# A change to a kernel

A Trainium2 kernel in raw Bass. Each change is traced through the code before it is run; then its result is given, and at the end why.

## The inputs

From the reference program:

~~~python
D_MODEL = 2048
BATCH = 1
SEQ = 256
DEPTH = 1
CHUNK = 64
D_HGRN = D_MODEL // 2
HGRN_HEAD_DIM = 128
HGRN_HEADS = D_HGRN // HGRN_HEAD_DIM
D_POOL = D_MODEL - D_HGRN
POOL_WINDOWS = (2, 4, 8, 16)
N_POOL_GROUPS = len(POOL_WINDOWS)
POOL_GROUP_DIM = D_POOL // N_POOL_GROUPS
D_IN = 4 * D_HGRN + D_POOL
D_FF = 5632
RMS_EPS = 1e-6
kernel_name = "hymba_style_hgrn2_pool_macaron_block"
_drawn_inputs = setup_inputs
def setup_inputs(seed: int = 0) -> dict:
    key = jax.random.key(seed)
    ks = jax.random.split(key, 20)
    n = jax.random.normal
    def gain(k, d):
        return 1.0 + 0.02 * n(k, (DEPTH, d), jnp.float32)
    return {
        "x": n(ks[0], (BATCH, SEQ, D_MODEL), jnp.float32),
        "ffn1_pre_g": gain(ks[1], D_MODEL),
        "ffn1_w_gate": n(ks[2], (DEPTH, D_MODEL, D_FF), jnp.float32) * D_MODEL ** -0.5,
        "ffn1_w_up": n(ks[3], (DEPTH, D_MODEL, D_FF), jnp.float32) * D_MODEL ** -0.5,
        "ffn1_w_down": n(ks[4], (DEPTH, D_FF, D_MODEL), jnp.float32) * D_FF ** -0.5,
        "ffn1_post_g": gain(ks[5], D_MODEL),
        "mix_pre_g": gain(ks[6], D_MODEL),
        "w_in": n(ks[7], (DEPTH, D_MODEL, D_IN), jnp.float32) * D_MODEL ** -0.5,
        "hgrn_lb_logits": n(ks[8], (DEPTH + 1, D_HGRN), jnp.float32),
        "hgrn_g_norm": gain(ks[9], HGRN_HEAD_DIM),
        "w_pool": n(ks[10], (DEPTH, N_POOL_GROUPS, POOL_GROUP_DIM, POOL_GROUP_DIM), jnp.float32) * POOL_GROUP_DIM ** -0.5,
        "pool_scale": gain(ks[11], D_POOL),
        "w_out": n(ks[12], (DEPTH, D_MODEL, D_MODEL), jnp.float32) * D_MODEL ** -0.5,
        "mix_post_g": gain(ks[13], D_MODEL),
        "ffn2_pre_g": gain(ks[14], D_MODEL),
        "ffn2_w_gate": n(ks[15], (DEPTH, D_MODEL, D_FF), jnp.float32) * D_MODEL ** -0.5,
        "ffn2_w_up": n(ks[16], (DEPTH, D_MODEL, D_FF), jnp.float32) * D_MODEL ** -0.5,
        "ffn2_w_down": n(ks[17], (DEPTH, D_FF, D_MODEL), jnp.float32) * D_FF ** -0.5,
        "ffn2_post_g": gain(ks[18], D_MODEL),
    }
def setup_inputs(seed=0):
    import zlib
    import numpy as np
    out = dict(_drawn_inputs(seed))
    spreads = {}
    factors = {'ffn1_pre_g': 3.28,
     'ffn1_post_g': 4.731,
     'hgrn_g_norm': 24.148,
     'pool_scale': 18.369,
     'mix_post_g': 10.977,
     'ffn2_pre_g': 18.521,
     'ffn2_post_g': 35.168}
    for name, (base, spread) in spreads.items():
        noise = np.random.default_rng([zlib.crc32(name.encode()), seed]).standard_normal(out[name].shape)
        drawn = base * np.exp(spread * noise) if base else spread * noise
        out[name] = __import__('jax').numpy.asarray(drawn.astype(out[name].dtype))
    for name, factor in factors.items():
        out[name] = (out[name] * factor).astype(out[name].dtype)
    return out
~~~

## The kernel

This version passes the check below. Parts that the changes do not touch are left out, as marked.

~~~python
import concourse.bass as bass
from concourse import mybir
from concourse.alu_op_type import AluOpType as ALU
from contextlib import ExitStack
P = 128
SEQ, D, FF = 256, 2048, 5632
TOK = SEQ // P
KC = D // P
FC = FF // P
NT = 512
FTILES = FF // NT
DN = D // NT
DH = D // 2
HEADS = DH // P
INTILES = 5 * DH // NT
WINDOWS = (2, 4, 8, 16)
WMAX = max(WINDOWS)
# ... lines 18 to 25 stand in the diff
OUT = IN + 8 * INTILES
U2 = OUT + 2 * KC
D2 = U2 + 16 * FTILES
END = D2 + 2 * FC
G_FFN1, G_MIX, G_FFN2, LB0, LB1, PSC = 0, 16, 32, 48, 56, 64
VROWS = 72
VEARLY = G_MIX
TB = (4, 5, 6)
JUNK = 7
def build(nc, x_d, g1pre_d, w1g_d, w1u_d, w1d_d, g1post_d, mixpre_d, win_d, lb_d, gnorm_d,
# ... lines 36 to 40 left out
    AX = mybir.AxisListType
    K = 1024
    base = (nc.sbuf_base + 63) // 64 * 64
# ... lines 44 to 51 stand in the diff
    xT_lo = at("xT_lo", 168, [P, KC, SEQ], f32r)
    x = at("x", 184, [P, TOK, D])
    nat = at("nat", 200, [P, TOK, NT])
    ident = at("ident", 204, [P, P])
    vrow = at("vrow", 204.5, [P, P])
    vcol = at("vcol", 205, [P, VROWS])
    ss = at("ss", 205.5, [P, 6, TOK, DN])
    ms = at("ms", 205.75, [P, 6, TOK])
    rr = at("rr", 205.875, [P, 6, TOK])
    mhalf = at("mhalf", 206, [P, TOK * HEADS])
    lbt = at("lbt", 206.125, [P, 6, HEADS])
# ... lines 63 to 70 stand in the diff
    T = at("T", 64, [P, HEADS, SEQ])
    pooledT = at("pooledT", 64, [P, HEADS, SEQ])
# ... lines 73 to 80 left out
    S = at("S", 124, [P, HEADS, 3 * P])
# ... lines 82 to 84 left out
    with ExitStack() as ctx:
        ps = [ctx.enter_context(nc.psum_tensor(f"ps{i}", [P, NT], f32)) for i in range(8)]
        def sem(name):
            return ctx.enter_context(nc.semaphore(name))
        raw_in = [sem(f"raw_in{i}") for i in range(RAW)]
        hi_ready, lo_ready = sem("hi_ready"), sem("lo_ready")
        w_used = sem("w_used")
        x_in = [sem(f"x_in{i}") for i in range(DN)]
        vec_in, vrest_in, gain_in, mixw_in = sem("vec_in"), sem("vrest_in"), sem("gain_in"), sem("mixw_in")
        ident_ok, consts_ok = sem("ident_ok"), sem("consts_ok")
        vcol_tr, vcol_ok = sem("vcol_tr"), sem("vcol_ok")
        silu_ok, h_ok = sem("silu_ok"), sem("h_ok")
        h_tr, h_hi, h_lo = sem("h_tr"), sem("h_hi"), sem("h_lo")
        y_done, y_free, y_sq = sem("y_done"), sem("y_free"), sem("y_sq")
# ... lines 99 to 104 stand in the diff
        lev_ready, lev_done, s_last = sem("lev_ready"), sem("lev_done"), sem("s_last")
        o_done, o_sq, hms_ok, hr_ok, orn_ok = (sem(n) for n in ("o_done", "o_sq", "hms_ok", "hr_ok", "orn_ok"))
        pool_mm, pool_ev, wp_mm, yp_hi, yp_lo = (sem(n) for n in ("pool_mm", "pool_ev", "wp_mm", "yp_hi", "yp_lo"))
        yrec_ok, yr_tr, yr_hi, yr_lo = (sem(n) for n in ("yrec_ok", "yr_tr", "yr_hi", "yr_lo"))
        out_ok = sem("out_ok")
# ... lines 110 to 113 left out
        out_kc = list(range(KC // 2, KC)) + list(range(KC // 2))
        def flat(ap):
            return ap.rearrange("p a b -> p (a b)")
        @block.sync
# ... lines 118 to 125 stand in the diff
                for m, w in enumerate((wg, wu)):
                    rows = w[0].rearrange("(c p) f -> p c f", p=P)
# ... lines 128 to 135 left out
            def down(b, w, order):
                rows = w[0].rearrange("(c p) n -> p c n", p=P)
                for i in range(2):
                    for n in range(0, len(order), 2):
                        load(b + len(order) * i + n, rows[:, order[n]:order[n] + 2, 1024 * i:1024 * (i + 1)], 2)
# ... lines 141 to 153 left out
                    load(IN + 8 * t + 2 * q, rows[:, 4 * q:4 * q + 4, in_cols[t]:in_cols[t] + NT], 4)
            down(OUT, wout_d, out_kc)
# ... lines 156 to 165 stand in the diff
            def link(ins):
                count[0] += 1
                ins.then_inc(gp, 1)
                pool.wait_ge(gp, count[0])
            link(nc.gpsimd.memset(ident[:], 0.0))
# ... lines 171 to 193 stand in the diff
                    link(nc.gpsimd.memset(band[:, wi, t:t + 1], 1.0 / (t + 1)))
                for c0, n in ((0, SEQ), (SEQ, P)):
# ... lines 196 to 211 left out
                        link(ins)
            ins.then_inc(consts_ok, 1)
# ... lines 214 to 231 stand in the diff
            before = []
            def square(dst, src, signal):
                if before:
                    act.wait_ge(*before[-1])
                squares[signal] += 1
                before.append((signal, squares[signal]))
                nc.scalar.activation(ps[JUNK][:], src, ACT.Square, accum_out=dst).then_inc(signal, 1)
            def x_hi_part(step, g0, s):
                act.wait_ge(x_tr, 8 * step + s + 1)
                for c in range(2):
                    k = 2 * s + c
# ... lines 243 to 297 stand in the diff
            act.wait_ge(vcol_ok, 1)
            x_hi_part(0, G_FFN1, 0)
            x_hi_part(0, G_FFN1, 1)
            for g in range(AHEAD):
# ... lines 302 to 313 stand in the diff
                if 1 <= t <= 4 and h == 4:
                    act.wait_ge(in_tr, t)
                    dst, fn = (T, ACT.Sigmoid) if t <= 2 else (qP, ACT.Copy)
                    h0 = 4 * ((t - 1) % 2)
# ... lines 318 to 331 left out
                if p == 73:
                    act.wait_ge(pool_mm, 1)
                    for c in range(2):
                        nc.scalar.activation(flat(pooledT[:, 2 * c:2 * c + 2, :]), ps[4 + c][:],
                                             ACT.Copy).then_inc(pool_ev, 1)
                if p == 76:
                    act.wait_ge(wp_mm, 1)
                    for c in range(8):
                        ins = nc.scalar.activation(yT_hi[:, 8 + c, :], ps[4 + c // 2][:, SEQ * (c % 2):SEQ * (c % 2 + 1)],
                                                   ACT.Copy, scale=vcol[:, PSC + c:PSC + c + 1])
# ... lines 342 to 353 stand in the diff
                    c0 = 0 if t < 4 else NT * (t % 2)
                    for b in range(TOK):
                        nc.scalar.activation(dst[:, b, c0:c0 + NT], ps[2 * (t % 2) + b][:],
                                             ACT.Silu if t >= 8 else ACT.Copy,
                                             scale=rr[:, 2, b:b + 1]).then_inc(nat_ok, 1)
            for i in range(2):
                for h in range(KC):
                    if i == 0 and h in (0, 4):
                        act.wait_ge(yr_tr, h // 4 + 1)
# ... lines 363 to 375 stand in the diff
            V = nc.vector
            def link(ins):
                count[0] += 1
                ins.then_inc(dv, 1)
                dve.wait_ge(dv, count[0])
            def lo(g, j=0):
                if isinstance(j, int) and g + 16 * j >= END:
                    return
                dve.wait_ge(hi_ready, j * 16 + (g + 1))
                V.tensor_tensor(wlo[:, g % RING, :], raw[:, g // 2 % RAW, 1024 * (g % 2):1024 * (g % 2 + 1)],
                                whi[:, g % RING, :].bitcast(f32), ALU.subtract).then_inc(lo_ready, 1)
            def x_lo_part(step, g0, s):
                dve.wait_ge(x_hi, 8 * step + s + 1)
                for c in range(2):
                    k = 2 * s + c
                    ins = V.scalar_tensor_tensor(out=xT_lo[:, k, :], in0=ps[TB[s % 3]][:, c * SEQ:(c + 1) * SEQ],
# ... lines 392 to 401 stand in the diff
                    V.tensor_tensor(flat(hT_lo[:, bass.ds(j * 4 + 2 * c, 2), :]), ps[4 + c][:],
# ... lines 403 to 418 stand in the diff
                    V.scalar_tensor_tensor(out=nat[:, t, :], in0=ps[2 + t][:], scalar=rr[:, k, t:t + 1],
                                           in1=nat[:, t, :], op0=ALU.mult, op1=ALU.mult).then_inc(h_ok, 1)
            def up(b):
# ... lines 422 to 466 stand in the diff
            x_lo_part(0, G_FFN1, 0)
            x_lo_part(0, G_FFN1, 1)
            for g in range(AHEAD):
                lo(g)
# ... lines 471 to 477 stand in the diff
                m = LEVELS[li]
# ... lines 479 to 485 left out
            def next_level(li):
# ... lines 487 to 491 left out
                ins = V.tensor_tensor(k[:, :, 0, :], k[:, :, 0, :], whole[1], ALU.mult)
                if li < len(LEVELS) - 1:
# ... lines 494 to 500 stand in the diff
                    link(V.tensor_tensor(tmp, vcol[:, LB0:LB0 + 8], vcol[:, LB1:LB1 + 8], ALU.max))
                    V.tensor_tensor(l0, vcol[:, LB0:LB0 + 8], tmp, ALU.subtract)
                    V.tensor_tensor(l1, vcol[:, LB1:LB1 + 8], tmp, ALU.subtract).then_inc(lb_in, 1)
# ... lines 504 to 561 left out
                if p == 77:
                    for c in range(4):
                        dve.wait_ge(yp_hi, c + 1)
                        for q in range(2):
                            n = 2 * c + q
                            ins = V.scalar_tensor_tensor(out=yT_lo[:, 8 + n, :], in0=ps[4 + c][:, SEQ * q:SEQ * (q + 1)],
                                                         scalar=vcol[:, PSC + n:PSC + n + 1],
                                                         in1=yT_hi[:, 8 + n, :].bitcast(f32),
# ... lines 570 to 576 stand in the diff
            for i in range(2):
                for h in range(KC):
                    if i == 0 and h in (0, 4):
                        for c in range(2):
                            dve.wait_ge(yr_hi, h // 2 + c + 1)
# ... lines 582 to 594 stand in the diff
            def three(bank, a_hi, a_lo, s, c0, start, stop):
                mm(bank, a_hi, whi[:, s, c0:c0 + NT], start=start, stop=False)
                mm(bank, a_hi, wlo[:, s, c0:c0 + NT], start=False, stop=False)
                return mm(bank, a_lo, whi[:, s, c0:c0 + NT], start=False, stop=stop)
            def narrow_half(g, j, n, banks, wait=None):
                pe.wait_ge(lo_ready, j * 16 + (g + 1))
                for c in range(2):
                    k = 2 * n + c
                    for t in range(TOK):
# ... lines 604 to 652 stand in the diff
                        for t in range(TOK):
# ... lines 654 to 656 left out
                    if each or c:
                        ins.then_inc(signal, 1)
            def hidden(f, j):
                pe.wait_ge(h_ok, j * 2 + (2 * FTILES * f + 2))
                if not isinstance(j, int) or j:
# ... lines 662 to 708 stand in the diff
                if 1 <= t <= 4 and h == 2:
                    pe.wait_ge(nat_ok, 2 * t)
# ... lines 711 to 768 left out
                if p == 78:
# ... lines 770 to 787 stand in the diff
_OUTS = [((1, SEQ, D), "float32")]
# ... lines 789 to 805 left out
~~~

## The check

Each version is built for the chip and then run in the instruction-level simulator with its race detector on. The run must end, and the outputs must be finite and agree with the reference within bounds. A version can fail by a data race, a semaphore race, a deadlock, NaN or inf, wrong values, a read of memory that it has not written, or a refusal by the build. The simulator fills memory that was never written with NaN and refuses most reads of bytes that still belong to an earlier tile.

## Change 1, to the kernel above

~~~diff
--- before.py
+++ after.py
@@ -18,8 +18,10 @@
 EPS = 1e-6
 LEVELS = (1, 2, 4, 8, 16, 32, 64)
 RAW = 4
-RING = 4
-AHEAD = RING - 1
+RING = 2 * RAW
+AHEAD = 5
+SPLIT = 4
+UNITS = ((0, 0), (0, 1), (1, 0), (1, 1), (0, 2), (1, 2), (0, 3), (1, 3))
 U1 = 0
 D1 = U1 + 16 * FTILES
 IN = D1 + 2 * FC
@@ -44,8 +46,8 @@
     def at(name, kib, shape, dt=f32):
         return nc.alloc_sbuf_tensor_at(name, shape, dt, offset=base + int(kib * K))
     raw = at("raw", 0, [P, RAW, 2048])
+    wlo = at("wlo", 0, [P, RING, 1024], f32r)
     whi = at("whi", 32, [P, RING, 1024], f32r)
-    wlo = at("wlo", 48, [P, RING, 1024], f32r)
     hT_hi = at("hT_hi", 64, [P, FC, SEQ], f32r)
     hT_lo = at("hT_lo", 108, [P, FC, SEQ], f32r)
     xT_hi = at("xT_hi", 152, [P, KC, SEQ], f32r)
@@ -63,8 +65,10 @@
     hss = at("hss", 206.375, [P, TOK, HEADS])
     hms = at("hms", 206.5, [P, TOK, HEADS])
     hrr = at("hrr", 206.625, [P, TOK, HEADS])
-    yg = at("yg", 152, [P, DN, TOK, NT])
-    gpost = at("gpost", 168, [P, D])
+    yg = {(t, n): at(f"yg{t}{n}", kib, [P, NT]) for (t, n), kib in
+          zip(((0, 0), (0, 1), (0, 2), (1, 2), (0, 3), (1, 3), (1, 0), (1, 1)),
+              (152, 154, 160, 162, 164, 166, 200, 202))}
+    gpost = at("gpost", 176, [P, D])
     yT_hi = hT_hi
     yT_lo = hT_lo
     vrest = at("vrest", 64, [P, P])
@@ -99,6 +103,7 @@
         ms_ok, r_ok = sem("ms_ok"), sem("r_ok")
         xn_ok, x_sq = sem("xn_ok"), sem("x_sq")
         x_tr, x_hi, x_lo = sem("x_tr"), sem("x_hi"), sem("x_lo")
+        u_tr, u_hi, u_lo = sem("u_tr"), sem("u_hi"), sem("u_lo")
         dv, gp = sem("dv"), sem("gp")
         nat_ok, in_tr, in_ev, fk_ok = sem("nat_ok"), sem("in_tr"), sem("in_ev"), sem("fk_ok")
         lb_in, lb_exp = sem("lb_in"), sem("lb_exp")
@@ -118,8 +123,8 @@
         def _(sp):
             def load(first_half, src, chunks, j=0):
                 n = first_half // 2
-                if not (isinstance(j, int) and first_half + 16 * j < 2 * RAW):
-                    sp.wait_ge(lo_ready, j * 16 + (first_half - 2 * RAW + 2))
+                if not (isinstance(j, int) and first_half + 16 * j < RING):
+                    sp.wait_ge(w_used, j * 16 + (first_half - RING + 2))
                 dst = raw[:, n % RAW, :].rearrange("p (c f) -> p c f", c=chunks)
                 sp.dma_start(dst, src).then_inc(raw_in[n % RAW], 16)
             def up_tile(b, j, wg, wu):
@@ -156,10 +161,11 @@
             up(U2, w2g_d, w2u_d)
             down(D2, w2d_d, list(range(FC)))
             ov = out_d[0].rearrange("(t p) d -> p t d", p=P)
-            for n in range(DN):
-                sp.wait_ge(xn_ok, TOK * DN * 2 + TOK * (n + 1))
-                sp.dma_start(ov[:, :, n * NT:(n + 1) * NT], x[:, :, n * NT:(n + 1) * NT]).then_inc(out_ok, 16)
-            sp.wait_ge(out_ok, 16 * DN)
+            stores = [(0, 0, 2), (0, 2, 2)] + [(1, n, 1) for n in range(DN)]
+            for t, n, w in stores:
+                sp.wait_ge(xn_ok, TOK * DN * 2 + DN * t + n + w)
+                sp.dma_start(ov[:, t, n * NT:(n + w) * NT], x[:, t, n * NT:(n + w) * NT]).then_inc(out_ok, 16)
+            sp.wait_ge(out_ok, 16 * len(stores))
         @block.gpsimd
         def _(pool):
             count = [0]
@@ -171,23 +177,20 @@
             nc.gpsimd.affine_select(out=ident[:], in_=ident[:], compare_op=ALU.not_equal, fill=1.0, base=0,
                                     pattern=[[-1, P]], channel_multiplier=1).then_inc(ident_ok, 1)
             link(nc.gpsimd.memset(mhalf[:], -0.5))
-            def inv_root(k, half):
-                pool.wait_ge(ms_ok, k + 1)
-                ins = nc.gpsimd.tensor_tensor(rr[:, k, :], ms[:, k, :], mhalf[:, 0:TOK], ALU.pow)
-                if half:
-                    link(ins)
-                    ins = nc.gpsimd.tensor_scalar(rr[:, k, :], rr[:, k, :], 0.5, None, ALU.mult)
-                ins.then_inc(r_ok, 1)
+            def inv_root(n, k, t0=0, t1=TOK):
+                pool.wait_ge(ms_ok, n)
+                nc.gpsimd.tensor_tensor(rr[:, k, t0:t1], ms[:, k, t0:t1], mhalf[:, t0:t1], ALU.pow).then_inc(r_ok, 1)
             def load_gain(b, gain):
                 pool.wait_ge(w_used, b)
                 pool.dma_start(gpost[:], gain[0:1, :].broadcast_to([P, D])).then_inc(gain_in, 16)
-            inv_root(0, False)
+            inv_root(1, 0)
             load_gain(D1, g1post_d)
-            inv_root(1, True)
+            inv_root(2, 1, 0, 1)
+            inv_root(3, 1, 1, 2)
             pool.wait_ge(w_used, IN)
             pool.dma_start(gn_sb[:], gnorm_d[0:1, :].broadcast_to([P, P])).then_inc(mixw_in, 16)
             pool.dma_start(wp_sb[:], wpool_d[0].rearrange("g (c p) d -> p (g c) d", p=P)).then_inc(mixw_in, 16)
-            inv_root(2, False)
+            inv_root(4, 2)
             for wi, w in enumerate(WINDOWS):
                 link(nc.gpsimd.memset(band[:, wi, :], 1.0 / w))
                 for t in range(w - 1):
@@ -214,18 +217,18 @@
             pool.wait_ge(hms_ok, 1)
             nc.gpsimd.tensor_tensor(flat(hrr[:]), flat(hms[:]), mhalf[:], ALU.pow).then_inc(hr_ok, 1)
             load_gain(OUT, mixpost_d)
-            inv_root(3, False)
-            inv_root(4, False)
+            inv_root(5, 3, 0, 1)
+            inv_root(6, 3, 1, 2)
+            inv_root(7, 4)
             load_gain(D2, g2post_d)
-            inv_root(5, True)
+            inv_root(8, 5, 0, 1)
+            inv_root(9, 5, 1, 2)
         @block.scalar
         def _(act):
             def hi(g, j=0):
                 if isinstance(j, int) and g + 16 * j >= END:
                     return
                 act.wait_ge(raw_in[g // 2 % RAW], j * 32 + 16 * (g // 2 // RAW + 1))
-                if not (isinstance(j, int) and g + 16 * j < RING):
-                    act.wait_ge(w_used, j * 16 + (g - RING + 1))
                 nc.scalar.activation(whi[:, g % RING, :], raw[:, g // 2 % RAW, 1024 * (g % 2):1024 * (g % 2 + 1)],
                                      ACT.Copy).then_inc(hi_ready, 1)
             squares = {x_sq: 0, y_sq: 0}
@@ -243,55 +246,106 @@
                     ins = nc.scalar.activation(xT_hi[:, k, :], ps[TB[s % 3]][:, c * SEQ:(c + 1) * SEQ],
                                                ACT.Copy, scale=vcol[:, g0 + k:g0 + k + 1])
                 ins.then_inc(x_hi, 1)
-            def x_square(k, step, n):
+            def x_square(n):
                 for t in range(TOK):
-                    if step:
-                        act.wait_ge(xn_ok, TOK * DN * (step - 1) + TOK * n + t + 1)
-                    square(ss[:, k, t, n:n + 1], x[:, t, n * NT:(n + 1) * NT], x_sq)
+                    square(ss[:, 0, t, n:n + 1], x[:, t, n * NT:(n + 1) * NT], x_sq)
+            def unit_square(k, step, u):
+                t, n = UNITS[u]
+                act.wait_ge(xn_ok, 8 * (step - 1) + u + 1)
+                square(ss[:, k, t, n:n + 1], x[:, t, n * NT:(n + 1) * NT], x_sq)
+            def unit_hi(step, g0, u):
+                t, n = UNITS[u]
+                act.wait_ge(u_tr, 8 * (step - 1) + u + 1)
+                act.wait_ge(xn_ok, 8 * (step - 1) + {0: 2, 4: 6, 6: 8}.get(u, u + 1))
+                for c in range(4):
+                    k = 4 * n + c
+                    ins = nc.scalar.activation(xT_hi[:, k, t * P:(t + 1) * P], ps[TB[u % 3]][:, c * P:(c + 1) * P],
+                                               ACT.Copy, scale=vcol[:, g0 + k:g0 + k + 1])
+                    if c % 2:
+                        ins.then_inc(u_hi, 1)
             def hidden_hi(f, j):
                 for c in range(2):
                     act.wait_ge(h_tr, j * 2 + (2 * FTILES * f + 1 + c))
                     nc.scalar.activation(flat(hT_hi[:, bass.ds(j * 4 + 2 * c, 2), :]), ps[4 + c][:],
                                          ACT.Copy).then_inc(h_hi, 1)
             def up_tile(b, j):
-                f, k, step = (0, 0, 0) if b == U1 else (1, 4, 2)
+                f, k = (0, 0) if b == U1 else (1, 4)
                 first = isinstance(j, int)
-                for h in range(16):
-                    if first and 6 <= h < 6 + DN:
-                        x_square(k, step, h - 6)
+                for h in range(SPLIT if first and f else 0, 16):
+                    if first and not f and 6 <= h < 6 + DN:
+                        x_square(h - 6)
                     if not first and h == 4:
                         hidden_hi(f, j - 1)
                     if h == (13 if first else 8):
                         act.wait_ge(w_used, j * 16 + (b + 8))
                         if first:
-                            act.wait_ge(r_ok, k + 1)
+                            act.wait_ge(r_ok, 7 if f else 1)
                         for t in range(TOK):
                             nc.scalar.activation(nat[:, t, :], ps[t][:], ACT.Silu,
                                                  scale=rr[:, k, t:t + 1]).then_inc(silu_ok, 1)
                     hi(b + h + AHEAD, j)
-                    if first and h < KC // 2 - 2:
-                        x_hi_part(step, G_FFN2 if f else G_FFN1, h + 2)
+                    if first and not f and h < KC // 2 - 2:
+                        x_hi_part(0, G_FFN1, h + 2)
             def up(b):
                 up_tile(b, 0)
                 with act.Fori(1, FTILES) as j:
                     up_tile(b, j)
-                hidden_hi(0 if b == U1 else 1, FTILES - 1)
-            def y_squares(k, d, b, i, n):
-                if n:
-                    act.wait_ge(w_used, b)
-                else:
-                    act.wait_ge(y_done, 2 * d + i + 1)
+            def y_square(k, i, t, n):
+                square(ss[:, k, t, 2 * i + n:2 * i + n + 1], ps[2 * n + t][:], y_sq)
+            def pair_middle(k, d, b):
+                act.wait_ge(y_done, 4 * d + 1)
+                y_square(k, 0, 0, 0)
+                y_square(k, 0, 1, 0)
+                act.wait_ge(w_used, b)
+                y_square(k, 0, 0, 1)
+                y_square(k, 0, 1, 1)
+                hi(b + AHEAD - 1)
+            def pair_last(k, d, b, between):
+                hi(b + 1)
                 for t in range(TOK):
-                    square(ss[:, k, t, 2 * i + n:2 * i + n + 1], ps[2 * n + t][:], y_sq)
-            def pair_end(k, d, b, i):
-                y_squares(k, d, b, i, 0)
-                y_squares(k, d, b, i, 1)
-                hi(b + AHEAD - 1)
+                    for n in range(2):
+                        if t and n:
+                            act.wait_ge(w_used, b)
+                        else:
+                            act.wait_ge(y_done, 4 * d + 2 + 2 * t + n)
+                        y_square(k, 1, t, n)
+                        between(t, n)
+            def boundary(d, k, b, g0):
+                def between(t, n):
+                    if (t, n) == (0, 1):
+                        hi(b + 2)
+                    if (t, n) == (1, 0):
+                        unit_hi(d + 1, g0, 0)
+                        hi(b + 3)
+                pair_last(k, d, b, between)
+                unit_hi(d + 1, g0, 1)
+                unit_hi(d + 1, g0, 2)
+                unit_hi(d + 1, g0, 3)
+                hi(b + 4)
+                unit_hi(d + 1, g0, 4)
+                unit_square(k + 1, d + 1, 0)
+                unit_square(k + 1, d + 1, 1)
+                unit_hi(d + 1, g0, 5)
+                hi(b + 5)
+                unit_square(k + 1, d + 1, 2)
+                unit_square(k + 1, d + 1, 3)
+                unit_hi(d + 1, g0, 6)
+                hi(b + 6)
+                unit_hi(d + 1, g0, 7)
+                unit_square(k + 1, d + 1, 4)
+                unit_square(k + 1, d + 1, 5)
+                hi(b + 7)
+                unit_square(k + 1, d + 1, 6)
+                unit_square(k + 1, d + 1, 7)
+                hi(b + 8)
             def down(b, d, k):
                 for i in range(2):
-                    for h in range(FC - 1):
+                    for h in range(FC - 1 if i == 0 else FC - SPLIT):
+                        if i == 0 and h == 4:
+                            hidden_hi(0 if b == D1 else 1, FTILES - 1)
                         hi(b + FC * i + h + AHEAD)
-                    pair_end(k, d, b + FC * (i + 1), i)
+                    if i == 0:
+                        pair_middle(k, d, b + FC)
             for row, vec in ((G_MIX, mixpre_d), (G_FFN2, g2pre_d), (LB0, lb_d), (PSC, psc_d)):
                 rows = vec.rearrange("a (c p) -> (a c) p", p=P)
                 act.dma_start(vrest[row - VEARLY:row - VEARLY + rows.shape[0], :], rows).then_inc(vrest_in, 16)
@@ -302,12 +356,9 @@
                 hi(g)
             up(U1)
             down(D1, 0, 1)
-            x_hi_part(1, G_MIX, 0)
-            x_hi_part(1, G_MIX, 1)
-            for p in range(8 * INTILES):
+            boundary(0, 1, IN, G_MIX)
+            for p in range(SPLIT, 8 * INTILES):
                 t, h = p // 8, p % 8
-                if 4 <= p < 4 + DN:
-                    x_square(2, 1, p - 4)
                 if p == 10:
                     act.wait_ge(lb_in, 1)
                     nc.scalar.activation(lbt[:, 0:2, :], lbt[:, 0:2, :], ACT.Exp).then_inc(lb_exp, 1)
@@ -342,12 +393,10 @@
                         if c % 2:
                             ins.then_inc(yp_hi, 1)
                 hi(IN + p + AHEAD)
-                if p < KC // 2 - 2:
-                    x_hi_part(1, G_MIX, p + 2)
                 if h == 7:
                     act.wait_ge(w_used, IN + 8 * t + 8)
                     if t == 0:
-                        act.wait_ge(r_ok, 3)
+                        act.wait_ge(r_ok, 4)
                     if 1 <= t <= 3:
                         act.wait_ge(in_tr, t)
                     dst = nat if t < 4 else (v_sb, u_sb, sg)[(t - 4) // 2]
@@ -363,13 +412,14 @@
                         for c in range(2):
                             nc.scalar.activation(flat(yT_hi[:, h + 2 * c:h + 2 * c + 2, :]), ps[4 + h // 2 + c][:],
                                                  ACT.Copy).then_inc(yr_hi, 1)
-                    if h < KC - 1:
+                    if h < (KC - 1 if i == 0 else KC - SPLIT):
                         hi(OUT + KC * i + h + AHEAD)
-                pair_end(3, 1, OUT + KC * (i + 1), i)
-            x_hi_part(2, G_FFN2, 0)
-            x_hi_part(2, G_FFN2, 1)
+                if i == 0:
+                    pair_middle(3, 1, OUT + KC)
+            boundary(1, 3, U2, G_FFN2)
             up(U2)
             down(D2, 2, 5)
+            pair_last(5, 2, END, lambda t, n: None)
         @block.vector
         def _(dve):
             count = [0]
@@ -392,10 +442,23 @@
                                                  scalar=vcol[:, g0 + k:g0 + k + 1], in1=xT_hi[:, k, :].bitcast(f32),
                                                  op0=ALU.mult, op1=ALU.subtract)
                 ins.then_inc(x_lo, 1)
-            def mean_square(k, signal, n):
+            def unit_lo(step, g0, u):
+                t, n = UNITS[u]
+                for c in range(4):
+                    k = 4 * n + c
+                    if c % 2 == 0:
+                        dve.wait_ge(u_hi, 16 * (step - 1) + 2 * u + c // 2 + 1)
+                    ins = V.scalar_tensor_tensor(out=xT_lo[:, k, t * P:(t + 1) * P], in0=ps[TB[u % 3]][:, c * P:(c + 1) * P],
+                                                 scalar=vcol[:, g0 + k:g0 + k + 1],
+                                                 in1=xT_hi[:, k, t * P:(t + 1) * P].bitcast(f32),
+                                                 op0=ALU.mult, op1=ALU.subtract)
+                    if c % 2:
+                        ins.then_inc(u_lo, 1)
+            def mean_square(k, signal, n, t0=0, t1=TOK, over=1.0):
                 dve.wait_ge(signal, n)
-                link(V.tensor_reduce(out=ms[:, k, :], in_=ss[:, k, :, :], op=ALU.add, axis=AX.X))
-                V.tensor_scalar(ms[:, k, :], ms[:, k, :], 1.0 / D, EPS, ALU.mult, ALU.add).then_inc(ms_ok, 1)
+                link(V.tensor_reduce(out=ms[:, k, t0:t1], in_=ss[:, k, t0:t1, :], op=ALU.add, axis=AX.X))
+                V.tensor_scalar(ms[:, k, t0:t1], ms[:, k, t0:t1], over / D, over * EPS,
+                                ALU.mult, ALU.add).then_inc(ms_ok, 1)
             def hidden_lo(f, j):
                 for c in range(2):
                     dve.wait_ge(h_hi, j * 2 + (2 * FTILES * f + 1 + c))
@@ -403,16 +466,16 @@
                                     flat(hT_hi[:, bass.ds(j * 4 + 2 * c, 2), :]).bitcast(f32),
                                     ALU.subtract).then_inc(h_lo, 1)
             def up_tile(b, j):
-                f, k, step = (0, 0, 0) if b == U1 else (1, 4, 2)
+                f, k = (0, 0) if b == U1 else (1, 4)
                 first = isinstance(j, int)
-                for h in range(16):
+                for h in range(SPLIT if first and f else 0, 16):
                     if first and h == 11:
-                        mean_square(k, x_sq, TOK * DN * (step + 1))
+                        mean_square(k, x_sq, 24 if f else 8)
                     if not first and h == 4:
                         hidden_lo(f, j - 1)
                     lo(b + h + AHEAD, j)
-                    if first:
-                        x_after_half(step, 3, G_FFN2 if f else G_FFN1, h)
+                    if first and not f and h < KC // 2 - 2:
+                        x_lo_part(0, G_FFN1, h + 2)
                 dve.wait_ge(w_used, j * 16 + (b + 16))
                 for t in range(TOK):
                     dve.wait_ge(silu_ok, j * 2 + (2 * FTILES * f + t + 1))
@@ -422,45 +485,88 @@
                 up_tile(b, 0)
                 with dve.Fori(1, FTILES) as j:
                     up_tile(b, j)
-                hidden_lo(0 if b == U1 else 1, FTILES - 1)
-            def y_gain(d, i, tiles):
-                for n, t in tiles:
-                    dve.wait_ge(y_sq, 8 * d + 4 * i + 2 * n + t + 1)
-                    c = 2 * i + n
-                    V.tensor_tensor(yg[:, c, t, :], ps[2 * n + t][:], gpost[:, c * NT:(c + 1) * NT],
-                                    ALU.mult).then_inc(y_free, 1)
-            def pair_end(d, k, b, i, g0):
-                y_gain(d, i, ((0, 0), (0, 1), (1, 0)))
-                if i:
-                    mean_square(k, y_sq, 8 * (d + 1))
-                y_gain(d, i, ((1, 1),))
-                if i:
-                    residual(d, k, g0)
+            def y_gain(d, i, t, n):
+                c = 2 * i + n
+                V.tensor_tensor(yg[t, c][:], ps[2 * n + t][:], gpost[:, c * NT:(c + 1) * NT],
+                                ALU.mult).then_inc(y_free, 1)
+            def pair_middle(d, b):
+                dve.wait_ge(y_done, 4 * d + 1)
+                y_gain(d, 0, 0, 0)
+                y_gain(d, 0, 1, 0)
+                dve.wait_ge(w_used, b)
+                y_gain(d, 0, 0, 1)
+                y_gain(d, 0, 1, 1)
                 lo(b + AHEAD - 1)
-            def residual(d, k, g0):
-                dve.wait_ge(r_ok, k + 1)
-                dve.wait_ge(y_free, 12 * (d + 1))
-                for n in range(2 if g0 is not None else DN):
-                    residual_tile(k, n)
-                if g0 is not None:
-                    x_lo_part(d + 1, g0, 0)
-                    x_lo_part(d + 1, g0, 1)
-            def residual_tile(k, n):
+            def last_gain(d, b, t, n):
+                if t and n:
+                    dve.wait_ge(w_used, b)
+                else:
+                    dve.wait_ge(y_done, 4 * d + 2 + 2 * t + n)
+                y_gain(d, 1, t, n)
+            def token_root(d, k, t):
+                mean_square(k, y_sq, 8 * d + 6 + 2 * t, t, t + 1, 1.0 if d == 1 else 4.0)
+            def residual(k, t, n):
+                xt = x[:, t, n * NT:(n + 1) * NT]
+                V.scalar_tensor_tensor(out=xt, in0=yg[t, n][:], scalar=rr[:, k, t:t + 1], in1=xt,
+                                       op0=ALU.mult, op1=ALU.add).then_inc(xn_ok, 1)
+            def boundary(d, k, b, g0):
+                def unit(u):
+                    residual(k, *UNITS[u])
+                lo(b + 1)
+                last_gain(d, b, 0, 0)
+                last_gain(d, b, 0, 1)
+                token_root(d, k, 0)
+                dve.wait_ge(y_free, 8 * d + 6)
+                dve.wait_ge(r_ok, 3 * d + 2)
+                unit(0)
+                unit(1)
+                last_gain(d, b, 1, 0)
+                lo(b + 2)
+                unit_lo(d + 1, g0, 0)
+                lo(b + 3)
+                last_gain(d, b, 1, 1)
+                token_root(d, k, 1)
+                unit_lo(d + 1, g0, 1)
+                dve.wait_ge(y_free, 8 * d + 8)
+                dve.wait_ge(r_ok, 3 * d + 3)
+                unit(2)
+                unit(3)
+                unit_lo(d + 1, g0, 2)
+                unit(4)
+                unit_lo(d + 1, g0, 3)
+                unit(5)
+                lo(b + 4)
+                unit_lo(d + 1, g0, 4)
+                unit(6)
+                unit_lo(d + 1, g0, 5)
+                unit(7)
+                lo(b + 5)
+                unit_lo(d + 1, g0, 6)
+                lo(b + 6)
+                unit_lo(d + 1, g0, 7)
+                lo(b + 7)
+                lo(b + 8)
+            def tail(d, k, b):
+                last_gain(d, b, 0, 0)
+                last_gain(d, b, 0, 1)
                 for t in range(TOK):
-                    xt = x[:, t, n * NT:(n + 1) * NT]
-                    V.scalar_tensor_tensor(out=xt, in0=yg[:, n, t, :], scalar=rr[:, k, t:t + 1], in1=xt,
-                                           op0=ALU.mult, op1=ALU.add).then_inc(xn_ok, 1)
-            def x_after_half(step, k, g0, h):
-                if h < KC // 2 - 2:
-                    x_lo_part(step, g0, h + 2)
-                if step and h in (0, 2):
-                    residual_tile(k, 2 + h // 2)
-            def down(b, d, k, g0):
+                    token_root(d, k, t)
+                    dve.wait_ge(y_free, 8 * d + 6 + 2 * t)
+                    dve.wait_ge(r_ok, 3 * d + 2 + t)
+                    for n in range(DN):
+                        residual(k, t, n)
+                    if t == 0:
+                        last_gain(d, b, 1, 0)
+                        last_gain(d, b, 1, 1)
+            def down(b, d):
                 dve.wait_ge(gain_in, 16 * (d + 1))
                 for i in range(2):
-                    for h in range(FC - 1):
+                    for h in range(FC - 1 if i == 0 else FC - SPLIT):
+                        if i == 0 and h == 4:
+                            hidden_lo(0 if b == D1 else 1, FTILES - 1)
                         lo(b + FC * i + h + AHEAD)
-                    pair_end(d, k, b + FC * (i + 1), i, g0)
+                    if i == 0:
+                        pair_middle(d, b + FC)
             dve.wait_ge(vcol_tr, 1)
             V.tensor_copy(vcol[:, 0:VEARLY], ps[0][:, 0:VEARLY]).then_inc(vcol_ok, 1)
             dve.wait_ge(vcol_ok, 1)
@@ -471,7 +577,8 @@
             dve.wait_ge(vcol_tr, 2)
             V.tensor_copy(vcol[:, VEARLY:VROWS], ps[3][:, 0:VROWS - VEARLY]).then_inc(vcol_ok, 1)
             up(U1)
-            down(D1, 0, 1, G_MIX)
+            down(D1, 0)
+            boundary(0, 1, IN, G_MIX)
             def level_pairs(tensor, m):
                 return flat(tensor[:]).rearrange("p (g two m) -> p g two m", two=2, m=m)
             def take_level(li):
@@ -494,7 +601,7 @@
                     link(ins)
                     ins = V.tensor_tensor(f[:, :, 1, m - 1:m], f[:, :, 1, m - 1:m], f[:, :, 0, m - 1:m], ALU.mult)
                 link(ins)
-            for p in range(8 * INTILES):
+            for p in range(SPLIT, 8 * INTILES):
                 t, h = p // 8, p % 8
                 if p == 7:
                     l0, l1, tmp, lb, omlb, rec = (lbt[:, n, :] for n in range(6))
@@ -570,7 +677,6 @@
                                                          op0=ALU.mult, op1=ALU.subtract)
                         ins.then_inc(yp_lo, 1)
                 lo(IN + p + AHEAD)
-                x_after_half(1, 1, G_MIX, p)
             dve.wait_ge(nat_ok, 20)
             for b in range(TOK):
                 V.tensor_tensor(orn[:, b, NT:DH], orn[:, b, NT:DH], sg[:, b, NT:DH], ALU.mult).then_inc(yrec_ok, 1)
@@ -582,13 +688,15 @@
                             V.tensor_tensor(flat(yT_lo[:, h + 2 * c:h + 2 * c + 2, :]), ps[4 + h // 2 + c][:],
                                             flat(yT_hi[:, h + 2 * c:h + 2 * c + 2, :]).bitcast(f32),
                                             ALU.subtract).then_inc(yr_lo, 1)
-                    if h < KC - 1:
+                    if h < (KC - 1 if i == 0 else KC - SPLIT):
                         lo(OUT + KC * i + h + AHEAD)
                 if i == 0:
                     dve.wait_ge(gain_in, 32)
-                pair_end(1, 3, OUT + KC * (i + 1), i, G_FFN2)
+                    pair_middle(1, OUT + KC)
+            boundary(1, 3, U2, G_FFN2)
             up(U2)
-            down(D2, 2, 5, None)
+            down(D2, 2)
+            tail(2, 5, END)
         @block.tensor
         def _(pe):
             mm = nc.tensor.matmul
@@ -604,49 +712,104 @@
                         ins = three(banks[t][:], xT_hi[:, k, t * P:(t + 1) * P], xT_lo[:, k, t * P:(t + 1) * P],
                                     g % RING, c * NT, k == 0, k == KC - 1)
                 ins.then_inc(w_used, 1)
-            def wide_tile(g, n, first, last, k, a_hi, a_lo, i=0, free=None):
-                for t in range(TOK):
-                    if free is not None:
-                        pe.wait_ge(y_free, i * 4 + (free + 2 * n + t + 1))
-                    ins = three(ps[2 * n + t][:], a_hi[:, k, t * P:(t + 1) * P], a_lo[:, k, t * P:(t + 1) * P],
-                                g % RING, n * NT, first, last)
-                return ins
-            def wide_pair(b, order, a_hi, a_lo, free, before, i=0, per=0):
+            def wide(g, n, t, k, a_hi, a_lo, start=False, stop=False):
+                return three(ps[2 * n + t][:], a_hi[:, k, t * P:(t + 1) * P], a_lo[:, k, t * P:(t + 1) * P],
+                             g % RING, n * NT, start, stop)
+            def wide_start(b, order, a_hi, a_lo, ready):
+                for n in range(2):
+                    ready(n)
+                    for h in range(2):
+                        if n == 0:
+                            pe.wait_ge(lo_ready, b + h + 1)
+                        for t in range(TOK):
+                            ins = wide(b + h, n, t, order[h], a_hi, a_lo, start=h == 0)
+                        if n:
+                            ins.then_inc(w_used, 1)
+            def wide_halves(b, order, a_hi, a_lo, before, h0, h1):
+                for h in range(h0, h1):
+                    before(h)
+                    pe.wait_ge(lo_ready, b + h + 1)
+                    for n in range(2):
+                        for t in range(TOK):
+                            ins = wide(b + h, n, t, order[h], a_hi, a_lo)
+                    ins.then_inc(w_used, 1)
+            def wide_end(b, order, a_hi, a_lo):
                 last = len(order) - 1
-                for h, k in enumerate(order[:-2]):
-                    before(h)
-                    pe.wait_ge(lo_ready, i * per + (b + h + 1))
-                    for n in range(2):
-                        ins = wide_tile(b + h, n, h == 0, False, k, a_hi, a_lo, i, free if h == 0 else None)
-                    ins.then_inc(w_used, 1)
-                pe.wait_ge(lo_ready, i * per + (b + last + 1))
+                pe.wait_ge(lo_ready, b + last + 1)
                 for n in range(2):
                     for h in (last - 1, last):
-                        ins = wide_tile(b + h, n, False, h == last, order[h], a_hi, a_lo)
-                        if n and h < last:
+                        for t in range(TOK):
+                            ins = wide(b + h, n, t, order[h], a_hi, a_lo, stop=h == last)
+                        if n:
                             ins.then_inc(w_used, 1)
                     if n == 0:
                         ins.then_inc(y_done, 1)
-                ins.then_inc(w_used, 1)
-            def transpose_x(step, s):
-                if step:
-                    pe.wait_ge(xn_ok, 8 * (step - 1) + 2 * (s // 2) + 2)
-                elif s % 2 == 0:
+            def wide_split(b, order, a_hi, a_lo, between=None):
+                last = len(order) - 1
+                for t in range(TOK):
+                    for n in range(2):
+                        for h in range(last - SPLIT + 1, last + 1):
+                            if between and t and n and h == last - SPLIT // 2 + 1:
+                                between()
+                            if not t and not n:
+                                pe.wait_ge(lo_ready, b + h + 1)
+                            ins = wide(b + h, n, t, order[h], a_hi, a_lo, stop=h == last)
+                            if t and n:
+                                ins.then_inc(w_used, 1)
+                        if not (t and n):
+                            ins.then_inc(y_done, 1)
+            def transpose_unit(step, u):
+                t, n = UNITS[u]
+                pe.wait_ge(xn_ok, 8 * (step - 1) + u + 1)
+                if 8 * (step - 1) + u >= 3:
+                    pe.wait_ge(u_lo, 16 * (step - 1) + 2 * (u - 2))
+                for c in range(4):
+                    k = 4 * n + c
+                    ins = nc.tensor.transpose(ps[TB[u % 3]][:, c * P:(c + 1) * P], x[:, t, k * P:(k + 1) * P], ident[:])
+                ins.then_inc(u_tr, 1)
+            def first_halves(b, d):
+                step = d + 1
+                transpose_unit(step, 1)
+                for t in range(TOK):
+                    pe.wait_ge(y_free, 8 * d + 5 + 2 * t)
+                    pe.wait_ge(y_sq, 8 * d + 5 + 2 * t)
+                    for h in range(SPLIT):
+                        if (t, h) in ((1, 0), (1, 1), (1, 2)):
+                            transpose_unit(step, h + 3)
+                        pe.wait_ge(u_lo, 16 * (step - 1) + 4 * t + h + 1)
+                        if t == 0:
+                            pe.wait_ge(lo_ready, b + h + 1)
+                        for c in range(2):
+                            k = 2 * h + c
+                            if (t, h, c) == (0, 2, 1):
+                                transpose_unit(step, 2)
+                            ins = three(ps[t][:], xT_hi[:, k, t * P:(t + 1) * P], xT_lo[:, k, t * P:(t + 1) * P],
+                                        (b + h) % RING, c * NT, k == 0, False)
+                        if t:
+                            ins.then_inc(w_used, 1)
+            def rest_of_units(step, h):
+                if h == SPLIT:
+                    transpose_unit(step, 6)
+                if h == SPLIT + 1:
+                    transpose_unit(step, 7)
+                pe.wait_ge(u_lo, 16 * (step - 1) + 4 * (h // 2) + 3 + h % 2)
+            def transpose_x(s):
+                if s % 2 == 0:
                     pe.wait_ge(x_in[s // 2], 16)
-                if 8 * step + s >= 3:
-                    pe.wait_ge(x_lo, 8 * step + s - 2)
+                if s >= 3:
+                    pe.wait_ge(x_lo, s - 2)
                 for c in range(2):
                     k = 2 * s + c
                     for t in range(TOK):
                         ins = nc.tensor.transpose(ps[TB[s % 3]][:, c * SEQ + t * P:c * SEQ + (t + 1) * P],
                                                   x[:, t, k * P:(k + 1) * P], ident[:])
                 ins.then_inc(x_tr, 1)
-            def x_before_half(step, h):
+            def x_before_half(h):
                 if h == 0:
-                    transpose_x(step, 0)
+                    transpose_x(0)
                 if h + 1 < KC // 2:
-                    transpose_x(step, h + 1)
-                pe.wait_ge(x_lo, 8 * step + h + 1)
+                    transpose_x(h + 1)
+                pe.wait_ge(x_lo, h + 1)
             def transpose_tile(src, c0, banks, signal, each):
                 for c in range(2):
                     for q in range(2):
@@ -662,47 +825,69 @@
                     pe.wait_ge(h_lo, j * 2 + 2 * FTILES * f)
                 transpose_tile(nat, 0, (4, 5), h_tr, True)
             def up_tile(b, j):
-                f, step = (0, 0) if b == U1 else (1, 2)
+                f = 0 if b == U1 else 1
                 first = isinstance(j, int)
-                for h in range(16):
+                for h in range(SPLIT if first and f else 0, 16):
                     if not first and h == 3:
                         hidden(f, j - 1)
                     if first and h < 8:
-                        x_before_half(step, h)
+                        if f:
+                            rest_of_units(2, h)
+                        else:
+                            x_before_half(h)
                     if first and not f and h == 1:
                         n = VROWS - VEARLY
                         pe.wait_ge(vrest_in, 64)
                         nc.tensor.transpose(ps[3][:, 0:n], vrest[0:n, :], ident[0:n, 0:n]).then_inc(vcol_tr, 1)
                     if first and not f and h == 8:
                         pe.wait_ge(vcol_ok, 2)
-                    if h == 0 and (f or not first):
+                    if h == 0 and not first:
                         pe.wait_ge(silu_ok, j * 2 + 2 * FTILES * f)
-                    if h == 8 and (f or not first):
+                    if h == 8 and not first:
                         pe.wait_ge(h_ok, j * 2 + 2 * FTILES * f)
+                    if h == 8 and first and f:
+                        pe.wait_ge(y_free, 16)
+                        pe.wait_ge(y_sq, 16)
                     narrow_half(b + h, j, h % 8, ps[0:2] if h < 8 else ps[2:4])
             def up(b):
                 up_tile(b, 0)
                 with pe.Fori(1, FTILES) as j:
                     up_tile(b, j)
-                hidden(0 if b == U1 else 1, FTILES - 1)
-            def down(b, d):
-                pe.sem_inc(y_free, 4)
+            def second_pair(d, b):
+                def ready(n):
+                    pe.wait_ge(y_free, 8 * d + 2 + 2 * n)
+                    pe.wait_ge(y_sq, 8 * d + 2 + 2 * n)
+                return ready
+            def down(b, d, last):
                 f = 0 if b == D1 else 1
+                order = list(range(FC))
                 pe.wait_ge(h_lo, 2 * FTILES * (f + 1) - 2)
+                def ready(n):
+                    pe.wait_ge((silu_ok, h_ok)[n], 2 * FTILES * (f + 1))
                 def before(h):
+                    if h == 3:
+                        hidden(f, FTILES - 1)
                     if h == FC - 4:
                         pe.wait_ge(h_lo, 2 * FTILES * (f + 1))
-                with pe.Fori(0, 2) as i:
-                    wide_pair(b, list(range(FC)), hT_hi, hT_lo, 12 * d, before, i, FC)
+                wide_start(b, order, hT_hi, hT_lo, ready)
+                wide_halves(b, order, hT_hi, hT_lo, before, 2, FC - 2)
+                wide_end(b, order, hT_hi, hT_lo)
+                wide_start(b + FC, order, hT_hi, hT_lo, second_pair(d, b))
+                wide_halves(b + FC, order, hT_hi, hT_lo, lambda h: None, 2, FC - SPLIT)
+                wide_split(b + FC, order, hT_hi, hT_lo, last)
             pe.wait_ge(ident_ok, 1)
             pe.wait_ge(vec_in, 16)
             nc.tensor.transpose(ps[0][:, 0:VEARLY], vrow[0:VEARLY, :], ident[0:VEARLY, 0:VEARLY]).then_inc(vcol_tr, 1)
             up(U1)
-            down(D1, 0)
-            for p in range(8 * INTILES):
+            down(D1, 0, lambda: transpose_unit(1, 0))
+            first_halves(IN, 0)
+            for p in range(SPLIT, 8 * INTILES):
                 t, h = p // 8, p % 8
                 if t == 0:
-                    x_before_half(1, h)
+                    rest_of_units(1, h)
+                if p == 8:
+                    pe.wait_ge(y_free, 8)
+                    pe.wait_ge(y_sq, 8)
                 if h == 0 and t >= 2:
                     pe.wait_ge(nat_ok, 2 * (t - 1))
                 narrow_half(IN + p, 0, h, ps[2 * (t % 2):2 * (t % 2) + 2])
@@ -770,18 +955,23 @@
                     pe.wait_ge(yrec_ok, 2)
                     pe.wait_ge(yp_lo, 4)
                     transpose_tile(orn, 0, (4, 5), yr_tr, False)
-            pe.wait_ge(nat_ok, 20)
-            pe.sem_inc(y_free, 4)
+            def ready_first(n):
+                pe.wait_ge(nat_ok, 18 + 2 * n)
             def before_first(h):
                 if h == 3:
                     pe.wait_ge(yrec_ok, 4)
                     transpose_tile(orn, NT, (6, 7), yr_tr, False)
                 if h in (8, 12):
                     pe.wait_ge(yr_lo, 2 * (h // 4 - 1))
-            wide_pair(OUT, out_kc, yT_hi, yT_lo, 12, before_first)
-            wide_pair(OUT + KC, out_kc, yT_hi, yT_lo, 16, lambda h: None)
+            wide_start(OUT, out_kc, yT_hi, yT_lo, ready_first)
+            wide_halves(OUT, out_kc, yT_hi, yT_lo, before_first, 2, KC - 2)
+            wide_end(OUT, out_kc, yT_hi, yT_lo)
+            wide_start(OUT + KC, out_kc, yT_hi, yT_lo, second_pair(1, OUT))
+            wide_halves(OUT + KC, out_kc, yT_hi, yT_lo, lambda h: None, 2, KC - SPLIT)
+            wide_split(OUT + KC, out_kc, yT_hi, yT_lo, lambda: transpose_unit(2, 0))
+            first_halves(U2, 1)
             up(U2)
-            down(D2, 2)
+            down(D2, 2, None)
 _INS = ["x", "ffn1_pre_g", "ffn1_w_gate", "ffn1_w_up", "ffn1_w_down", "ffn1_post_g", "mix_pre_g", "w_in",
         "hgrn_lb_logits", "hgrn_g_norm", "w_pool", "pool_scale", "w_out", "mix_post_g", "ffn2_pre_g",
         "ffn2_w_gate", "ffn2_w_up", "ffn2_w_down", "ffn2_post_g"]
~~~

### Trace

**1. The diff in order.**
- Constants: `RING` is 8, `AHEAD` 5, `SPLIT` 4, and `UNITS` is new.
- `wlo` moves onto `raw` (0 to 32 KiB); `whi` covers 32 to 64 KiB.
- `yg` becomes eight 2 KiB tiles over `xT_hi` and `nat`; `gpost` moves to 176.
- Semaphores `u_tr`, `u_hi`, `u_lo` are added.
- SP: loads wait on `w_used`; there are six output stores.
- Pool: `inv_root` runs per token for k = 1, 3, 5, and its 0.5 factor is gone.
- ACT: `hi` loses its `w_used` wait; `unit_hi`, `unit_square`, `pair_middle`, `pair_last`, `boundary` are new.
- DVE: `unit_lo`, `boundary`, `tail` are new; `y_gain` loses its `y_sq` wait.
- PE: `wide_start`, `wide_halves`, `wide_end`, `wide_split`, `transpose_unit`, `first_halves`, `rest_of_units` are new; the `sem_inc(y_free, 4)` calls go.

**2. Does `wlo` overwrite unread raw data?** Half g sits in `raw` at (g//2%4)*8 + (g%2)*4 KiB, which is (g%8)*4 KiB, the address of `wlo[g%8]`. The subtract is elementwise in place, after `hi_ready` g+1, so ACT has read that half. fp32 `tensor_tensor` has no two-port mode, so no second half runs ahead.

**3. Ring reuse.** A load of g, g+1 waits `w_used >= g-6`: halves g-8 and g-7 are finished on PE. `hi(g)` follows through `raw_in`, and `lo(g)` through `hi_ready`. The removed `w_used` wait in `hi` is covered by that chain. First trip: g = 0..7 load freely; g = 8 needs 2. In the loops 16 is a multiple of 8, so slots repeat.

**4. Half coverage.** U1=0, D1=176, IN=264, OUT=344, U2=376, D2=552, END=640. `up` ends at `hi(D1+4)`. D1 first pass covers +5..+47, `pair_middle` +48, second pass +49..+88 = IN. `boundary` covers IN+1..IN+8, and p=4 starts at IN+9. OUT: +5..+19, +20, +21..+32 = U2. `lo` follows the same series, so nothing is skipped or doubled.

**5. PSUM reuse by wide pairs.** `y_free` and `y_sq` count (0,0),(1,0),(0,1),(1,1), then 5..8 for the second pair. `second_pair` waits 8d+2 for banks 0 and 1, then 8d+4 for banks 2 and 3. `first_halves` waits 5 for bank 0 and 7 for bank 1; p=8 waits 8, and U2's h=8 waits 16. The first pair in `down` waits `silu_ok` 22(f+1) for banks 0,1 and `h_ok` for 2,3. OUT waits `nat_ok` 18, then 20, matching tiles 8 and 9. `y_done` rises once in `wide_end` and three times in `wide_split`, matching 4d+1..4d+4.

**6. Overlaid tiles.** `xT_hi[k]` is at 152+k KiB. Unit 0 writes k 0..3, over yg(0,0) and yg(0,1); `{0: 2, ...}` waits for both residuals. Units 1 and 3 hit k 4..7, with no yg. Unit 4 writes k 8..11 over yg(0,2), yg(1,2) and waits 6; unit 6 waits 8. `gpost` is `xT_lo` k 8..15, first rewritten by `unit_lo` 4, after `wait_ge(y_free, 8*d+8)`. yg(1,0) and yg(1,1) use `nat`: `hidden_lo` at h=4 has followed `h_tr`, so the transposes are finished. The next `nat` write on ACT follows its `xn_ok` waits.

**7. Can the boundary deadlock (d=0)?** PE ends passes (0,0),(0,1),(1,0) with `y_done` 2,3,4. ACT runs `hi(b+1)`, then squares 5 and 6. DVE runs `lo(b+1)`, gains, root (`y_sq` 6), `r_ok` 2, units 0 and 1. PE's `between` in pass (1,1) needs only `xn_ok` 1. `hi(b+2)` needs `w_used` E-4, already reached. ACT then takes unit_hi 0, `hi(b+3)`, and square 8 after `w_used` b; DVE takes unit_lo 0, `lo(b+3)`, root 1, unit_lo 1, residuals 2 and 3. PE transposes unit 1, computes h 0..3 on `u_lo` 1..4, and transposes unit 2 on `xn_ok` 3. Unit 3 needs `xn_ok` 4, `u_lo` 2; unit 4 needs 5 and 4; unit 5 needs 6 and 6. Each is produced before DVE blocks on a later `u_hi`. Unit_hi 6 waits `xn_ok` 8; residual 7 stands before unit_lo 6. `hi(b+8)` needs `w_used` b+2, given by `first_halves` at t=1. No cycle.

**8. Unit counts.** h=4 reads k 8,9 of units 4 and 5: counts 9 and 11, and the wait is 4*2+3 = 11. h=5 waits 12, h=6 waits 15, h=7 waits 16. Step 2, unit 0 waits `u_lo` 12, not 14, but bank 4 has since been handed on through `yr_lo` 4, waited on at h=12.

**9. Roots.** `ms_ok` runs k0:1, k1:2,3, k2:4, k3:5,6, k4:7, k5:8,9, matching `inv_root`. `r_ok` waits are 1; 2,3; 4; 5,6; 7; 8,9. `over=4.0` inside a power of -0.5 supplies the old 0.5, with EPS scaled alike. `x_sq` reaches 24 for U2. The mix's k=2 mean stands in left-out lines.

**10. Hidden tile 10 and stores.** PE transposes it at h=3, ACT and DVE convert at h=4, and `h_lo` 22(f+1) is awaited at h=40, where chunks 40..43 are first read. Stores wait 18, 20, then 21..24, matching `tail`'s order; six increments give 96.

**11. Same-bank reads.** `y_gain` now waits only `y_done`, so DVE and ACT may read ps[0] together; `unit_lo` starts on `u_hi` after two of four chunks while ACT reads the same bank. The Trainium skill's PSUM page says read against read on one bank and quadrant collides on silicon and can return wrong data. That is a real hardware hazard. As a memory race neither access writes, so order cannot change simulated values. Whether the detector counts two reads is not shown by the code.

**12. Weighing.** Ring, counts, overlays and wait cycles close. The open place is step 11: a possible B if the detector polices bank reads. The riskiest new write, `unit_hi` over `yg`, is closed by `{0: 2, 4: 6, 6: 8}.get(u, u + 1)`. The forecast is a pass in this simulator, with the reservation of step 11.

Verdict before the run: it passes the check (chance of passing: 69 in 100).

### Result

The version failed with a data race.

~~~text
PsumBankConflict: PSUM bank conflict (core 0): Activation READ(ps0) and the earlier DVE READ(ps0) both use PSUM bank 0, partitions 0-31, and nothing orders them: the earlier instruction is DVE instruction #289 and engine Activation is only synchronized with DVE instructions through #284.
Prior Instruction I-2197 : DVE TensorTensor wait:S[y_done]>=1 out=[dt.float32@yg00_69_set:[[512, 128], [1, 512]]] in=[dt.float32@ps0_set:[[512, 128], [1, 512]], dt.float32@gpost_77_set:[[2048, 128], [1, 512]]] op=AluOpType.mult  update:S[y_free]++1
Current Instruction I-1023 : ACT Activation wait:S[x_sq]>=8 out=[dt.float32@ps7_set:[[512, 128], [1, 512]], dt.float32@ss_61_set+8:[[48, 128], [1, 1]]] in=[dt.float32@ps0_set:[[512, 128], [1, 512]], 0, 1, 0] func=ActivationFunctionType.Square  update:S[y_sq]++1
~~~

## Trying a fix

Step 11 already found this fault: `y_gain` on DVE (#289, `y_done`>=1) and the ACT Square both read `ps0`, and Activation is synchronized only through #284. `unit_lo` has the same slip: its first `u_hi` wait passes while `unit_hi` still reads that bank.

~~~diff
--- before.py
+++ after.py
@@ -447,6 +447,6 @@
                 for c in range(4):
                     k = 4 * n + c
-                    if c % 2 == 0:
-                        dve.wait_ge(u_hi, 16 * (step - 1) + 2 * u + c // 2 + 1)
+                    if c == 0:
+                        dve.wait_ge(u_hi, 16 * (step - 1) + 2 * u + 2)
                     ins = V.scalar_tensor_tensor(out=xT_lo[:, k, t * P:(t + 1) * P], in0=ps[TB[u % 3]][:, c * P:(c + 1) * P],
                                                  scalar=vcol[:, g0 + k:g0 + k + 1],
@@ -487,4 +487,5 @@
                     up_tile(b, j)
             def y_gain(d, i, t, n):
+                dve.wait_ge(y_sq, 8 * d + 4 * i + (2 * t + n if i else 2 * n + t) + 1)
                 c = 2 * i + n
                 V.tensor_tensor(yg[t, c][:], ps[2 * n + t][:], gpost[:, c * NT:(c + 1) * NT],
~~~

Squares count 1..4 with n outer and 5..8 with t outer, so each gain now follows the square of its own bank, and each `unit_lo` follows all of `unit_hi`. The new risk is a deadlock: square 8 stands behind `unit_hi` 0, which needs residuals 0 and 1 and the transpose only; DVE has issued those residuals before gain 8. No cycle shows. A conflict or count fault that the first one hid remains possible. Chance of passing: 80 in 100.

The patched version passed the check.

The run confirms that the build and the simulator's check accept both new orders; it was not run on a chip. The patch cures the fault. It gives up the overlap of each gain with its own square, and the start of `unit_lo` halfway through `unit_hi`. The `u_lo` signals per two chunks stay. The `unit_lo` hunk was not tested alone, so whether the check would have reported that place is not shown.

## Why change 1 failed

The deciding rule is stated by the message and by the Trainium skill's PSUM page: two engines on one bank and quadrant need an order, reads included. Before the change, the `y_sq` wait in `y_gain` put each gain after its square, and `x_lo_part` waited for an `x_hi` signal given after the last chunk.

By that page a chip is harmed too: overlapping read pairs raised `PSUM_COLLISION` and mostly returned wrong data. This kernel on a chip is not run.

The trace in hindsight. Step 11 set its own finding aside because "neither access writes" and because the detector's view of two reads was "not shown by the code". The rule concerns the bank, not the values, and the page cited there counts reads against reads. The diff's removal of `dve.wait_ge(y_sq, 8 * d + 4 * i + 2 * n + t + 1)` showed that the order between the two reads had been dropped. Step 12 then forecast a pass against that finding.

Step 5 checked PE's writes against both readers but never the readers against each other. Step 11's second site, `unit_lo` starting after two of four chunks, is a likely second conflict, not run alone; the patched version does not have it. Step 11 also says that `y_gain` waits only `y_done`. That is false for the two n=1 gains of `pair_middle` and for gain (1,1) in `last_gain`, which wait on `w_used`; that wait does not order them against their squares either. The recounts in steps 4, 7, 8, 9 and 10 hold.

To carry over. When a change removes a wait between ACT and DVE reads of one PSUM bank, or signals partway through a bank's reads, check that some semaphore still orders the two readers. Accesses of two engines to one bank and quadrant conflict when nothing orders them, even if both are reads.
